# A change to a kernel

A Trainium2 kernel in raw Bass. Each change is traced through the code before it is run; then its result is given, and at the end why.

## The inputs

From the reference program:

~~~python
D_MODEL = 2048
BATCH = 1
SEQ = 512
DEPTH = 1
DEC_BATCH = 1
DEC_SEQ = 32
PAST_LEN = 128
CHUNK = 64
EPS = 1e-6
NEG = -1e30
GLA_HEADS = 4
GLA_DK = D_MODEL // 2 // GLA_HEADS
GLA_DV = D_MODEL // GLA_HEADS
GLA_GATE_RANK = 16
GLA_TAU = 16.0
SWA_HEADS = 16
SWA_KV_HEADS = 4
SWA_GROUP = SWA_HEADS // SWA_KV_HEADS
SWA_HEAD_DIM = 64
SWA_WINDOW = 128
SWA_BACK_CHUNKS = SWA_WINDOW // CHUNK
N_MEM = 256
MEM_HEADS = 4
MEM_HEAD_DIM = 256
REL_BUCKETS = 32
REL_MAX_DIST = 128
PEER_HEADS = 8
PEER_N_KEYS = 128
PEER_N_EXPERTS = PEER_N_KEYS * PEER_N_KEYS
PEER_QDIM = 256
PEER_TOPK = 16
PEER_BLOCK = 128
IN_SIZES = (GLA_HEADS * GLA_DK, GLA_HEADS * GLA_DK, GLA_HEADS * GLA_DV, GLA_HEADS * GLA_DV, GLA_GATE_RANK,
            SWA_HEADS * SWA_HEAD_DIM, SWA_KV_HEADS * SWA_HEAD_DIM, SWA_KV_HEADS * SWA_HEAD_DIM,
            MEM_HEADS * MEM_HEAD_DIM, 3 * D_MODEL)
IN_TOTAL = sum(IN_SIZES)
kernel_name = 'hybrid_stream_gla_swa_mem_peer'
~~~

The reference program's inputs, by name, type and shape:

~~~text
x_prompt: float32 [1, 512, 2048]
x_sample: float32 [1, 32, 2048]
mem_prompt: float32 [1, 256, 2048]
cache_mem_k: float32 [1, 1, 256, 4, 256]
cache_mem_v: float32 [1, 1, 256, 4, 256]
cache_swa_k: float32 [1, 1, 128, 4, 64]
cache_swa_v: float32 [1, 1, 128, 4, 64]
state_gla: float32 [1, 1, 4, 256, 512]
g_mix: float32 [1, 2048]
w_in: float32 [1, 2048, 14864]
w_gla_a2: float32 [1, 16, 1024]
b_gla_a: float32 [1, 1024]
g_gla_o: float32 [1, 512]
w_gla_o: float32 [1, 2048, 2048]
swa_sinks: float32 [1, 16]
w_swa_o: float32 [1, 1024, 2048]
g_mem: float32 [1, 2048]
w_mem_kv: float32 [1, 2048, 2048]
w_mem_o: float32 [1, 1024, 2048]
w_out: float32 [1, 2048, 2048]
rel_table: float32 [32, 16]
g_ffn: float32 [1, 2048]
w_peer_q: float32 [1, 2048, 2048]
g_peer_q: float32 [1, 256]
peer_keys: float32 [1, 8, 2, 128, 128]
peer_u: float32 [1, 16384, 2048]
peer_v: float32 [1, 16384, 2048]
g_final: float32 [2048]
~~~

## The kernel

This version passes the check below. Parts that the changes do not touch are left out, as marked.

~~~python
import math
from contextlib import ExitStack
import numpy as np
import concourse.bass as bass
from concourse import mybir
F32 = mybir.dt.float32
F32R = mybir.dt.float32r
U32 = mybir.dt.uint32
ALU = mybir.AluOpType
ACT = mybir.ActivationFunctionType
AX_X = mybir.AxisListType.X
P = 128
D_MODEL = 2048
KD = D_MODEL // P
SEQ, DEC_SEQ = 512, 32
T = SEQ + DEC_SEQ
HALF = T // 2
HALVES = ((0, HALF), (HALF, HALF))
N_MEM = 256
EPS = 1e-6
CHUNK = 64
N_CHUNKS = SEQ // CHUNK
BLOCKS = [(c * CHUNK, CHUNK) for c in range(N_CHUNKS)] + [(SEQ, DEC_SEQ)]
GLA_HEADS, GLA_DK, GLA_DV, GLA_RANK, GLA_TAU = 4, 256, 512, 16, 16.0
SWA_HEADS, SWA_KV, SWA_GROUP, SWA_HD, SWA_WINDOW = 16, 4, 4, 64, 128
BAND = SWA_WINDOW + CHUNK
MEM_HEADS, MEM_HD = 4, 256
REL_BUCKETS, REL_MAX_DIST = 32, 128
PEER_HEADS, N_KEYS, PEER_HD, TOPK = 8, 128, 256, 16
PIECE_K = 8
PIECE = PIECE_K * P
RING = 4
MEM_BLOCKS = 2 * MEM_HEADS * MEM_HD // P
# ... lines 34 to 41 left out
PIECES_MEM = MEM_BLOCKS * 2
# ... lines 43 to 47 left out
AT_MEM = 0
AT_IN = AT_MEM + PIECES_MEM
# ... lines 50 to 73 left out
C_ALL = C_EPS + 1
G_MIX, G_MEM, G_FFN, G_FINAL, G_GLA, G_PEER, G_ALL = 0, 16, 32, 48, 64, 68, 70
class Steps:
    def __init__(self, sem, names):
        self.sem, self.names, self.next = sem, list(names), 0
# ... lines 79 to 84 left out
def needed(value):
    return not isinstance(value, int) or value > 0
WAITED = {}
def held(engine):
    engine.sem_inc(WAITED[engine.engine], 1)
def rounds(engine, n, body):
    body(0)
    if n > 1:
        with engine.Fori(1, n) as q:
            body(q)
def row(ap, i):
    if isinstance(i, int):
        return ap[i]
    names = " ".join("abcd"[:ap.ndim - 1])
    return ap[bass.ds(i, 1)].rearrange(f"o {names} -> (o {names.split()[0]}) {' '.join(names.split()[1:])}")
def row_of(x, k):
    return x[:, k, :] if isinstance(k, int) else x[:, bass.ds(k, 1), :].rearrange("p o t -> p (o t)")
class Core:
    def __init__(self, nc, ctx, io):
        self.nc, self.io = nc, io
        self.ps = ctx.enter_context(nc.psum_tensor("ps", [P, 8, 512], F32))
# ... lines 106 to 108 left out
        self.const = ctx.enter_context(nc.sbuf_tensor("const_sb", [P, C_ALL], F32))
        self.gain = ctx.enter_context(nc.sbuf_tensor("gain_sb", [P, G_ALL], F32))
        sem = lambda name: ctx.enter_context(nc.semaphore(name))
# ... lines 112 to 114 left out
        self.piece_used = sem("piece_used")
        self.const_loaded = sem("const_loaded")
        for engine in (nc.sync, nc.gpsimd, nc.tensor, nc.scalar, nc.vector):
            WAITED[engine.engine] = sem(f"waited_{engine.engine}".replace(".", "_"))
        self.ctx = ctx
        self.ident = self.const[:, C_IDENT:C_IDENT + P]
        self.ones = self.const[:, C_ONES:C_ONES + P]
        self.eps = self.const[:, C_EPS:C_EPS + 1]
    def sem(self, name):
        return self.ctx.enter_context(self.nc.semaphore(name))
# ... lines 125 to 137 left out
    def load_piece(self, sp, slot, i):
        if needed(i - RING + 1):
            sp.wait_ge(self.split_done, i - RING + 1)
        held(sp)
        sp.dma_start(self.raw[:, slot, :], row(self.io["weights"], i)).then_inc(self.raw_loaded[slot], 16)
    def load_pieces(self, sp, a, b):
        self._pieces(sp, a, min(b, N_PIECES), lambda slot, i, turn: self.load_piece(sp, slot, i))
    def split_piece(self, pool, slot, i, turn):
        if needed(i - RING + 1):
            pool.wait_ge(self.piece_used, i - RING + 1)
        pool.wait_ge(self.raw_loaded[slot], 16 * (turn + 1))
        held(pool)
        pool.tensor_scalar(self.whi[:, slot, :], self.raw[:, slot, :], 1.0, 1.0, ALU.mult,
                           ALU.mult).then_inc(self.hi_done, 1)
        pool.wait_ge(self.hi_done, i + 1)
        held(pool)
        pool.tensor_tensor(self.wlo[:, slot, :], self.raw[:, slot, :],
                           self.whi[:, slot, :].bitcast(F32), ALU.subtract).then_inc(self.split_done, 1)
    def split_pieces(self, pool, a, b):
        self._pieces(pool, a, min(b, N_PIECES), lambda slot, i, turn: self.split_piece(pool, slot, i, turn))
    def use_piece(self, pe, slot, i, blocks):
        pe.wait_ge(self.split_done, i + 1)
        held(pe)
        for kk, (accs, his, los, first, last, *more) in enumerate(blocks):
# ... lines 162 to 167 left out
            for acc, x in zip(accs, his):
                pe.matmul(acc, hi, x, start=first, stop=False)
            for acc, x in zip(accs, los):
                pe.matmul(acc, hi, x, start=False, stop=False)
            for acc, x in zip(accs, his):
                mm = pe.matmul(acc, lo, x, start=False, stop=last)
            if done:
                mm.then_inc(done, 1)
        mm.then_inc(self.piece_used, 1)
    def acc(self, buf, halves=HALVES):
        return [self.ps[:, 2 * buf + h, 0:n] for h, (_, n) in enumerate(halves)]
    def acc_view(self, buf, rows=P):
        return self.ps[0:rows, 2 * buf:2 * buf + 2, 0:HALF]
def halves_of(x):
    return x.rearrange("p (h t) -> p h t", h=2)
def parts(x, k, halves=HALVES):
    return [x[:, k, t0:t0 + n] for t0, n in halves]
class Norm:
    def __init__(self, core, ctx, name, x, n_chunks, n, gain_at, hi, lo, bank, x_ready, x_value=16):
        nc = core.nc
        sb = lambda s, shape: ctx.enter_context(nc.sbuf_tensor(f"{name}_{s}", shape, F32))
        self.core, self.x, self.n_chunks, self.n, self.gain_at = core, x, n_chunks, n, gain_at
# ... lines 190 to 196 stand in the diff
        self.scaled, self.hi_ready = core.sem(f"{name}_scaled"), core.sem(f"{name}_hi_ready")
        self.lo_ready = core.sem(f"{name}_lo_ready")
        h = n // 2
        self.sum = [core.ps[:, bank + j, 0:h] for j in range(2)]
        self.sum_view = core.ps[:, bank:bank + 2, 0:h]
        self.halves = ((0, h), (h, h))
    def scalar(self, act):
        for k in range(self.n_chunks):
            act.wait_ge(self.x_ready, self.x_value(k))
            if needed(k - 1):
                act.wait_ge(self.sq_used, k - 1)
            act.activation(self.sq[:, k % 2, :], self.x[:, k, :], ACT.Square).then_inc(self.sq_ready, 1)
        self.root(act)
        self.copies(act)
    def root(self, act):
        act.wait_ge(self.sq_used, self.n_chunks)
        act.activation(self.std[:, :].rearrange("p (h t) -> p h t", h=2), self.sum_view, ACT.Sqrt,
# ... lines 214 to 221 stand in the diff
    def add_square(self, pe, k, slot, first, last):
        pe.wait_ge(self.sq_ready, k + 1)
        held(pe)
        for out, (t0, n) in zip(self.sum, self.halves):
            mm = pe.matmul(out, self.core.ones, self.sq[:, slot, t0:t0 + n], start=first, stop=last)
        mm.then_inc(self.sq_used, 1)
    def vector(self, dve, out=None):
        self.invert(dve)
        self.scale(dve, out)
    def invert(self, dve):
        dve.wait_ge(self.std_ready, 1)
# ... lines 233 to 259 stand in the diff
        self.pieces = pieces
        self.ready, self.stored = core.sem(f"{name}_ready"), core.sem(f"{name}_stored")
    def stage(self, ctx, name):
        self.out = ctx.enter_context(self.core.nc.sbuf_tensor(f"{name}_beside", [P, T], F32))
    def piece(self, pe, n, phase, piece):
        if piece == 0 and needed(n):
            pe.wait_ge(self.ready, n)
            held(pe)
        self.core.use_piece(pe, (self.at + self.pieces * phase + piece) % RING,
                            self.pieces * n + (self.at + piece), [
            (self.core.acc(3), parts(self.hi, k), parts(self.lo, k), k == 0, k == PIECE_K * self.pieces - 1)
            for k in range(PIECE_K * piece, PIECE_K * (piece + 1))])
    def tensor(self, pe, n, phase):
        for piece in range(self.pieces):
            self.piece(pe, n, phase, piece)
    def scalar(self, act, n):
        if needed(n):
            act.wait_ge(self.stored, 16 * n)
            held(act)
        act.wait_ge(self.core.piece_used, self.pieces * n + (self.at + self.pieces))
        held(act)
        act.activation(halves_of(self.out[:, :]), self.core.acc_view(3), self.func).then_inc(self.ready, 1)
        act.wait_ge(self.ready, n + 1)
        held(act)
# ... lines 284 to 387 stand in the diff
            core.split_pieces(pool, AT_IN + RING, AT_LATER + RING)
        def one_block(pe, b, u, in_round):
            if needed(b - 3):
                pe.wait_ge(out_ready, b - 3)
            held(pe)
            for piece in range(2):
                starts = isinstance(b, int) and b == 0
                core.use_piece(pe, (AT_IN + 2 * in_round + piece) % RING, 2 * b + (AT_IN + piece), [
                    (core.acc(u), parts(hi, k), parts(lo, k), k == 0, k == KD - 1,
                     (norm.lo_ready, k + 1) if starts else None, None)
                    for k in range(PIECE_K * piece, PIECE_K * (piece + 1))])
        @block.tensor
        def _(pe):
            one_block(pe, 0, 3, 0)
            def body(q):
                for u in range(4):
                    one_block(pe, 4 * q + (u + 1), u, u + 1)
# ... lines 405 to 411 stand in the diff
                act.wait_ge(core.piece_used, 2 * b + (AT_IN + 2))
                held(act)
                act.activation(halves_of(stage[:, u, :]), core.acc_view(u), func).then_inc(out_ready, 1)
                act.wait_ge(out_ready, b + 1)
                held(act)
                act.dma_start(row(io["proj"], b), stage[:, u, :]).then_inc(stored[u], 16)
            def some(func):
                def body(q):
                    for u in range(4):
                        one(4 * q + (u + 1), u, q + (u == 3), func)
                return body
            one(0, 3, 0, ACT.Copy)
            rounds(act, plain, some(ACT.Copy))
            with act.Fori(plain, plain + gates) as q:
# ... lines 426 to 434 stand in the diff
    ps, ident = core.ps, core.ident
    with ExitStack() as ctx:
        sb = lambda name, shape: ctx.enter_context(nc.sbuf_tensor(f"gla_sb_{name}", shape, F32))
        a_low, a2, bias = sb("a_low", [GLA_RANK, T]), sb("a2", [GLA_RANK, GLA_DK]), sb("bias", [P, KC])
        q, k = sb("q", [P, KC, T]), sb("k", [P, KC, T])
        v, r = sb("v", [P, VC, T]), sb("r", [P, VC, T])
        z = sb("z", [P, KC, T])
        z_abs, z_min = sb("z_abs", [P, KC, T]), sb("z_min", [P, KC, T])
        z_exp = z_log = rest = e_rest = z_abs
        loga, cum = z_min, sb("cum", [P, KC, T])
# ... lines 445 to 453 left out
        ssq, std, inv = sb("ssq", [CHUNK, NB]), sb("std", [CHUNK, NB]), sb("inv", [CHUNK, NB])
        silu, o_tok = r, v_tok
        squares = z_min
        hi = ctx.enter_context(nc.sbuf_tensor("gla_side_hi", [P, PIECE_K, T], F32R))
        lo = ctx.enter_context(nc.sbuf_tensor("gla_side_lo", [P, PIECE_K, T], F32R))
        side_loaded, side_hi, side_lo = core.sem("gla_side_loaded"), core.sem("gla_side_hi"), core.sem("gla_side_lo")
        side = Beside(core, "gla_side", hi, lo, AT_MERGE, ACT.Copy, io["branches"], pieces=1)
# ... lines 461 to 470 left out
        act_s = Steps(core.sem("gla_act"), ["abs", "exp", "log"] + [f"v{b}" for b in range(V_FIRST)]
                      + ["e_pos", "e_neg"] + [f"v{b}" for b in range(V_FIRST, NB)] + ["e_rest"] + pairs
                      + [s + b for b in blocks for s in ("sq", "std", "o")] + ["sq_s", "std_s", "o_s", "silu"])
        dve_s = Steps(core.sem("gla_dve"), ["z0", "z1", "min", "loga", "cum0", "cum1", "rest", "rest_s", "q_dec",
# ... lines 475 to 487 left out
        block = ctx.enter_context(nc.Block())
# ... lines 489 to 493 left out
        def _(sp):
            sp.dma_start(a_low[:, :], io["proj"][B_GA, 0:GLA_RANK, :]).then_inc(low_loaded, 16)
            def head(h):
# ... lines 497 to 503 left out
                sp.dma_start(bias[:, :], cols(io["gla_bias"], KC, h)).then_inc(small_loaded, 16)
# ... lines 505 to 532 left out
            sp.wait_ge(core.piece_used, AT_MERGE + KD)
# ... lines 534 to 539 left out
        def _(pool):
            core.split_pieces(pool, AT_MERGE + RING, AT_GLA_OUT + RING)
# ... lines 542 to 639 left out
        def _(act):
            def head(h):
# ... lines 642 to 647 left out
                act.activation(z_exp[:, :, :], z_abs[:, :, :], ACT.Exp, scale=-1.0).then_inc(*act_s.did("exp"))
                act.wait_ge(act_s.sem, act_s.at("exp", h))
                held(act)
                act.activation(z_log[:, :, :], z_exp[:, :, :], ACT.Ln, bias=1.0).then_inc(*act_s.did("log"))
                side.scalar(act, SIDE * h + 1)
                def copy_values(some_blocks):
                    for b in some_blocks:
# ... lines 655 to 657 left out
                        act.activation(v_tok[0:w, b, :], ps[0:w, 4 + b % 2, :], ACT.Copy).then_inc(*act_s.did(f"v{b}"))
# ... lines 659 to 661 left out
                act.activation(e_pos[:, :, :], cum[:, :, :], ACT.Exp, scale=1.0 / GLA_TAU).then_inc(*act_s.did("e_pos"))
                act.activation(e_neg[:, :, :], cum[:, :, :], ACT.Exp, scale=-1.0 / GLA_TAU).then_inc(*act_s.did("e_neg"))
# ... lines 664 to 666 left out
                act.activation(e_rest[:, :, :], rest[:, :, :], ACT.Exp, scale=1.0 / GLA_TAU).then_inc(*act_s.did("e_rest"))
                side.scalar(act, SIDE * h + 2)
                for n, name in enumerate(pairs):
# ... lines 670 to 673 left out
                    act.activation(k_tok[0:w, 2 * n:2 * n + n_b, :],
                                             ps[0:w, bank, 0:n_b * GLA_DK].rearrange("p (b k) -> p b k", b=n_b),
                                             ACT.Copy).then_inc(*act_s.did(name))
                side.scalar(act, SIDE * h + 3)
                for b, (t0, w) in enumerate(BLOCKS):
# ... lines 679 to 681 left out
                    act.activation(squares[0:w, 0, 0:GLA_DV], o, ACT.Square,
                                   accum_out=ssq[0:w, b:b + 1]).then_inc(*act_s.did(name_of("sq", b)))
                    act.wait_ge(act_s.sem, act_s.at(name_of("sq", b), h))
                    held(act)
                    act.activation(std[0:w, b:b + 1], ssq[0:w, b:b + 1], ACT.Sqrt, bias=core.eps[0:w],
                                   scale=1.0 / GLA_DV).then_inc(*act_s.did(name_of("std", b)))
                    act.wait_ge(dve_s.sem, dve_s.at(name_of("inv", b), h))
                    held(act)
                    act.activation(o_tok[0:w, b, :], o, ACT.Copy,
                                   scale=inv[0:w, b:b + 1]).then_inc(*act_s.did(name_of("o", b)))
# ... lines 692 to 698 left out
                act.dma_start(row(io["state_prompt"], h), state[:, 0, :, :]).then_inc(stored, 16)
                act.dma_start(row(io["state_sample"], h), state_out[:, :, :]).then_inc(stored, 16)
# ... lines 701 to 703 left out
            def split(branch):
                act.wait_ge(side_loaded, 16 * (branch + 1))
                act.activation(hi[:, :, :], lo[:, :, :].bitcast(F32), ACT.Copy).then_inc(side_hi, 1)
# ... lines 707 to 710 left out
        def _(dve):
            dve.memset(att[:, :], 0.0).then_inc(att_cleared, 1)
            dve.memset(att_s[:, :], 0.0).then_inc(att_cleared, 1)
            def head(h):
# ... lines 715 to 726 left out
                dve.tensor_tensor(loga[:, :, :], z_min[:, :, :], z_log[:, :, :], ALU.subtract).then_inc(*dve_s.did("loga"))
                dve.wait_ge(dve_s.sem, dve_s.at("loga", h))
                held(dve)
                for c in range(KC):
                    dve.tensor_tensor_scan(cum[:, c, :], core.const[:, C_KEEP:C_KEEP + T], loga[:, c, :],
                                                     0.0, ALU.mult, ALU.add).then_inc(*dve_s.did(f"cum{c}"))
                dve.wait_ge(dve_s.sem, dve_s.at("cum1", h))
                held(dve)
                for name, t0, n_b, w in (("rest", 0, N_CHUNKS, CHUNK), ("rest_s", SEQ, 1, DEC_SEQ)):
                    split = lambda x: x[:, :, t0:t0 + n_b * w].rearrange("p c (b t) -> p (c b) t", b=n_b) \
                        if n_b == 1 else x[:, :, t0:t0 + n_b * w].rearrange("p c (b t) -> p c b t", b=n_b)
                    last = split(cum)[..., w - 1:w]
# ... lines 739 to 790 left out
                for c in range(VC):
                    gain = core.gain[:, G_GLA + c:G_GLA + c + 1]
                    dve.scalar_tensor_tensor(out[:, c, SEQ:T], ps[:, 5, c * DEC_SEQ:(c + 1) * DEC_SEQ], gain,
                                             silu[:, c, SEQ:T], ALU.mult, ALU.mult)
                    last = dve.scalar_tensor_tensor(out[:, c, 0:SEQ], ps[:, c, 0:SEQ], gain,
                                                    silu[:, c, 0:SEQ], ALU.mult, ALU.mult)
                last.then_inc(*dve_s.did("out"))
            def invert(b, h):
                w = BLOCKS[b][1]
                dve.wait_ge(act_s.sem, act_s.at(name_of("std", b), h))
                held(dve)
                dve.reciprocal(inv[0:w, b:b + 1], std[0:w, b:b + 1]).then_inc(*dve_s.did(name_of("inv", b)))
# ... lines 803 to 810 left out
def stage_swa(core, later):
    nc, io = core.nc, core.io
    ps, ident = core.ps, core.ident
    NB = len(BLOCKS)
    N_REL = BAND + CHUNK - 1
    with ExitStack() as ctx:
        sb = lambda name, shape: ctx.enter_context(nc.sbuf_tensor(f"swa_sb_{name}", shape, F32))
        table, buckets = sb("table", [REL_BUCKETS, SWA_HEADS]), sb("buckets", [REL_BUCKETS, N_REL])
        rows = sb("rows", [SWA_HEADS, N_REL])
        bias = sb("bias", [P, SWA_KV * 2, BAND])
# ... lines 821 to 828 left out
        neg_max, total, inv = sb("neg_max", [P, 2, 2]), sb("total", [P, 2, 2]), sb("inv", [P, 2, 2])
# ... lines 830 to 832 left out
        sem = lambda name: core.sem(f"swa_{name}")
# ... lines 834 to 857 left out
        block = ctx.enter_context(nc.Block())
# ... lines 859 to 883 left out
        def _(pool):
            core.split_pieces(pool, AT_LATER + RING, AT_LATER_MEM + RING)
# ... lines 886 to 1090 left out
def stage_memory(core, later):
    nc, io = core.nc, core.io
    ps, ident = core.ps, core.ident
    TILES = [(t0, P) for t0 in range(0, SEQ, P)] + [(SEQ, DEC_SEQ)]
    NT, KC, MC = len(TILES), MEM_HD // P, N_MEM // P
    with ExitStack() as ctx:
        sb = lambda name, shape: ctx.enter_context(nc.sbuf_tensor(f"ma_sb_{name}", shape, F32))
# ... lines 1098 to 1102 left out
        total, inv = sb("total", [P, 2]), sb("inv", [P, 2])
        o = sb("o", [P, KC, T])
        sem = lambda name: core.sem(f"ma_{name}")
# ... lines 1106 to 1120 left out
        block = ctx.enter_context(nc.Block())
        scale = MEM_HD ** -0.5
# ... lines 1123 to 1127 left out
        def _(sp):
            core.load_pieces(sp, AT_LATER_MEM + RING, AT_MERGE + RING)
        @block.gpsimd
        def _(pool):
            core.split_pieces(pool, AT_LATER_MEM + RING, AT_MERGE + RING)
# ... lines 1133 to 1195 left out
        def _(act):
            def exps(u, h):
# ... lines 1198 to 1202 left out
                act.activation(p[0:n, u % 2, :], ps[0:n, u % 2, 0:N_MEM], ACT.Exp,
                                         bias=neg_max[0:n, u % 2:u % 2 + 1], scale=scale,
# ... lines 1205 to 1287 left out
        self.loaded = [core.sem(f"{name}_loaded{s}") for s in range(KD // self.N)]
        self.hi_ready, self.lo_ready = core.sem(f"{name}_hi_ready"), core.sem(f"{name}_lo_ready")
        self.hi, self.lo, self.source = hi, lo, source.rearrange("b p t -> p b t")
    def sync(self, sp):
        for s, loaded in enumerate(self.loaded):
            chunks = slice(s * self.N, (s + 1) * self.N)
            sp.dma_start(self.lo[:, chunks, :].bitcast(F32), self.source[:, chunks, :]).then_inc(loaded, 16)
    def scalar(self, act):
        for k in range(KD):
            act.wait_ge(self.loaded[k // self.N], 16)
            act.activation(self.hi[:, k, :], self.lo[:, k, :].bitcast(F32), ACT.Copy).then_inc(self.hi_ready, 1)
    def vector(self, dve):
        for k in range(KD):
            dve.wait_ge(self.hi_ready, k + 1)
            dve.tensor_tensor(self.lo[:, k, :], self.lo[:, k, :].bitcast(F32), self.hi[:, k, :].bitcast(F32),
                              ALU.subtract).then_inc(self.lo_ready, 1)
def stage_merge(core, merged_hi, merged_lo):
    nc, io = core.nc, core.io
    with ExitStack() as ctx:
        hi = ctx.enter_context(nc.sbuf_tensor("br_hi", [P, KD, T], F32R))
        lo = ctx.enter_context(nc.sbuf_tensor("br_lo", [P, KD, T], F32R))
# ... lines 1309 to 1311 left out
        part = ctx.enter_context(nc.sbuf_tensor("br_part", [P, 2, T], F32))
        load = SplitLoad(core, "br", hi, lo, io["gla_out"])
        loaded = [core.sem(f"br_terms_loaded{b}") for b in range(3)]
        split = core.sem("br_merged_hi")
        dve_s = Steps(core.sem("br_dve"), ["y1", "y2", "y0", "sum1", "sum2", "rest"])
        block = ctx.enter_context(nc.Block())
        @block.sync
        def _(sp):
            load.sync(sp)
            core.load_pieces(sp, AT_GLA_OUT + RING, AT_OUT + RING)
        @block.gpsimd
        def _(pool):
            core.split_pieces(pool, AT_GLA_OUT + RING, AT_OUT + RING)
        @block.tensor
        def _(pe):
            def body(q):
                for u in range(2):
                    j = 2 * q + u
                    if needed(q):
                        pe.wait_ge(dve_s.sem, dve_s.at("y0", j - 2))
                        held(pe)
                    for piece in range(2):
                        starts = isinstance(j, int) and j == 0
                        core.use_piece(pe, (AT_GLA_OUT + 2 * u + piece) % RING, 4 * q + (AT_GLA_OUT + 2 * u + piece), [
                            (core.acc(u), parts(hi, k), parts(lo, k), k == 0, k == KD - 1,
                             (load.lo_ready, k + 1) if starts else None, None)
                            for k in range(PIECE_K * piece, PIECE_K * (piece + 1))])
            rounds(pe, KD // 2, body)
        @block.scalar
        def _(act):
            load.scalar(act)
            def body(q):
                for u in range(2):
                    j = 2 * q + u
                    for b in range(3):
                        if needed(j):
                            act.wait_ge(dve_s.sem, dve_s.at(f"y{b}", j - 1))
                        held(act)
                        act.dma_start(gate[:, b, :], row(io["proj"], j + (B_GATE + KD * b))).then_inc(loaded[b], 16)
                        if b:
                            act.dma_start(other[:, b - 1, :], row(io["branches"], j + KD * (b - 1))
                                          ).then_inc(loaded[b], 16)
                    act.wait_ge(dve_s.sem, dve_s.at("sum2", j))
                    held(act)
                    act.activation(row_of(merged_hi, j), m[:, :], ACT.Copy).then_inc(split, 1)
            rounds(act, KD // 2, body)
        @block.vector
        def _(dve):
            load.vector(dve)
            def body(q):
# ... lines 1362 to 1372 left out
                        dve.wait_ge(dve_s.sem, dve_s.at("rest", j - 1))
# ... lines 1374 to 1389 left out
def stage_output_and_query(core, hi, lo):
    nc, io = core.nc, core.io
    with ExitStack() as ctx:
        x = ctx.enter_context(nc.sbuf_tensor("oq_x", [P, KD, T], F32))
        stage = ctx.enter_context(nc.sbuf_tensor("oq_stage", [P, 4, T], F32))
        x_loaded, added = core.sem("oq_x_loaded"), core.sem("oq_added")
# ... lines 1396 to 1398 left out
        norm = Norm(core, ctx, "ffn", x, KD, T, G_FFN, hi, lo, 6, added, lambda k: k + 1)
        block = ctx.enter_context(nc.Block())
        rows = lambda name: io[name].rearrange("b p t -> p b t")
        @block.sync
        def _(sp):
            sp.dma_start(x[:, :, :], io["x"]).then_inc(x_loaded, 16)
            core.load_pieces(sp, AT_OUT + RING, AT_UP + RING)
        @block.gpsimd
        def _(pool):
            core.split_pieces(pool, AT_OUT + RING, AT_UP + RING)
        def blocks(pe, first_piece, accs, read, between):
            def body(q):
                for u in range(4):
                    b = 4 * q + u
                    if needed(b - (accs - 1)):
                        pe.wait_ge(read, b - (accs - 1))
                    held(pe)
                    for piece in range(2):
                        i = first_piece + 2 * u + piece
                        starts = accs == 4 and isinstance(b, int) and b == 0
                        core.use_piece(pe, i % RING, i + 8 * q, [
                            (core.acc(u % accs), parts(hi, k), parts(lo, k), k == 0, k == KD - 1,
                             (norm.lo_ready, k + 1) if starts else None, None)
                            for k in range(PIECE_K * piece, PIECE_K * (piece + 1))])
                    between(q, u)
            rounds(pe, KD // 4, body)
        @block.tensor
        def _(pe):
            def square(q, u):
                if isinstance(q, int) and q == 0 and u < 2:
                    return
                norm.add_square(pe, 4 * q + (u - 2), u % 2, isinstance(q, int) and q == 0 and u == 2, False)
            blocks(pe, AT_OUT, 2, added, square)
            for k in (KD - 2, KD - 1):
                norm.add_square(pe, k, k % 2, False, k == KD - 1)
            blocks(pe, AT_PQ, 4, out_ready, lambda q, u: None)
        @block.scalar
        def _(act):
# ... lines 1437 to 1439 left out
            def body(q):
                for u in range(4):
                    b = 4 * q + u
                    if needed(16 * q):
                        act.wait_ge(stored[u], 16 * q)
                    act.wait_ge(core.piece_used, AT_PQ + 2 * b + 2)
                    held(act)
                    act.activation(halves_of(stage[:, u, :]), core.acc_view(u), ACT.Copy).then_inc(out_ready, 1)
                    act.wait_ge(out_ready, b + 1)
                    held(act)
                    act.dma_start(row(io["peer_q"], b), stage[:, u, :]).then_inc(stored[u], 16)
# ... lines 1451 to 1455 left out
        def _(dve):
            dve.wait_ge(x_loaded, 16)
            for b in range(KD):
                dve.wait_ge(core.piece_used, AT_OUT + 2 * b + 2)
                held(dve)
                dve.tensor_tensor(halves_of(x[:, b, :]), core.acc_view(b % 2), halves_of(x[:, b, :]),
                                  ALU.add).then_inc(added, 1)
            norm.vector(dve)
TILES = [(0, P), (P, P), (2 * P, P), (TD, SPARSE), (3 * P, TD - 3 * P)]
NT = len(TILES)
SPARSE_TILE, SHORT = 3, TD - 3 * P
class Up:
    def __init__(self, core, ctx, hi, lo):
        self.core, self.hi, self.lo = core, hi, lo
# ... lines 1470 to 1472 left out
    def piece(self, pe, n, phase, piece):
# ... lines 1474 to 1480 left out
    def tensor(self, pe, n, phase):
        for piece in range(2):
            self.piece(pe, n, phase, piece)
    def scalar(self, act, pair, parity):
        n = 2 * pair + parity
        if needed(pair):
            act.wait_ge(self.stored[parity], 16 * pair)
            held(act)
        act.wait_ge(self.core.piece_used, 2 * n + (AT_UP + 2))
        held(act)
        act.activation(self.out[:, parity, :], self.core.ps[:, 6 + parity, 0:TD], ACT.Gelu).then_inc(self.ready, 1)
        act.wait_ge(self.ready, n + 1)
        held(act)
        act.dma_start(row(self.core.io["up"], n), self.out[:, parity, :]).then_inc(self.stored[parity], 16)
# ... lines 1495 to 1497 left out
        sb = lambda name, shape, dt=F32: ctx.enter_context(nc.sbuf_tensor(f"sp_{name}", shape, dt))
        self.core = core
# ... lines 1500 to 1502 left out
        self.x_ready, self.dotted = core.sem("sp_x_ready"), core.sem("sp_dotted")
# ... lines 1504 to 1531 left out
def stage_select(core, up, sparse):
    nc, io = core.nc, core.io
    ps = core.ps
    KC = PEER_HD // P
    K2 = TOPK * TOPK
    with ExitStack() as ctx:
        sb = lambda name, shape, dt=F32: ctx.enter_context(nc.sbuf_tensor(f"sel_sb_{name}", shape, dt))
        q, qn, sq = sb("q", [P, KC, T]), sb("qn", [P, KC, T]), sb("sq", [P, KC, T])
        std, rstd = sb("std", [P, T]), sb("rstd", [P, T])
# ... lines 1541 to 1549 left out
        total, inv = sb("total", [P, NT]), sb("inv", [P, NT])
        chosen = sb("chosen", [P, NT, 3, SLOTS])
        turned = sparse.turned
        sem = lambda name: core.sem(f"sel_{name}")
# ... lines 1554 to 1560 left out
        block = ctx.enter_context(nc.Block())
        iota16 = core.const[:, C_IOTA16:C_IOTA16 + TOPK]
        @block.sync
        def _(sp):
            core.load_pieces(sp, AT_UP + RING, AT_UP_GATES + RING)
        @block.gpsimd
        def _(pool):
            core.split_pieces(pool, AT_UP + RING, AT_UP_GATES + RING)
# ... lines 1569 to 1571 left out
                pe.wait_ge(act_s.sem, act_s.at("sq", h))
# ... lines 1573 to 1601 left out
        def _(act):
# ... lines 1603 to 1606 left out
            def head(h, last=False):
# ... lines 1608 to 1612 left out
                act.activation(halves_of(std[:, :]), core.acc_view(0), ACT.Sqrt, bias=core.eps,
                                         scale=1.0 / PEER_HD).then_inc(*act_s.did("std"))
# ... lines 1615 to 1638 left out
        def _(dve):
# ... lines 1640 to 1642 left out
            def head(h):
                dve.wait_ge(act_s.sem, act_s.at("std", h))
# ... lines 1645 to 1648 left out
                dve.wait_ge(dve_s.sem, dve_s.at("rstd", h))
# ... lines 1650 to 1677 left out
                shape = [P, NT, TOPK, TOPK]
# ... lines 1679 to 1706 left out
                dve.tensor_scalar(rank_i[:, 0], best_i[:, :, :], 4, None, ALU.logical_shift_right).then_inc(*dve_s.did("row"))
# ... lines 1708 to 1736 left out
                dve.tensor_reduce(total[:, :], e[:, :, :], AX_X, ALU.add).then_inc(*dve_s.did("total"))
                dve.wait_ge(dve_s.sem, dve_s.at("total", h))
# ... lines 1739 to 1749 left out
def stage_gates(core, up, sparse, hi, lo):
    nc, io = core.nc, core.io
    ps = core.ps
# ... lines 1753 to 1756 left out
    with ExitStack() as ctx:
        sb = lambda name, shape, dt=F32: ctx.enter_context(nc.sbuf_tensor(f"g_sb_{name}", shape, dt))
# ... lines 1759 to 1762 left out
        sem = lambda name: core.sem(f"g_{name}")
        hot, product, copied, ident_ready = sem("hot"), sem("product"), sem("copied"), sem("ident_ready")
        stored = [sem(f"stored{s}") for s in range(2)]
        block = ctx.enter_context(nc.Block())
        iota = core.const[:, C_IOTA:C_IOTA + N_KEYS]
        @block.sync
        def _(sp):
            core.load_pieces(sp, AT_UP_GATES + RING, AT_DOWN + RING)
        @block.gpsimd
        def _(pool):
            s = 0
            for n, i in enumerate(range(AT_UP_GATES + RING, AT_DOWN + RING)):
                while s < SLOTS and 6 * (s - GATHERS) <= 5 * n:
                    sparse.gather(pool, "u", buf, s, sparse.dotted)
                    s += 1
                core.split_piece(pool, i % RING, i, i // RING)
            while s < SLOTS:
                sparse.gather(pool, "u", buf, s, sparse.dotted)
                s += 1
# ... lines 1782 to 1854 left out
def stage_experts(core, sparse):
    nc, io = core.nc, core.io
    ps = core.ps
    LAST = N_SETS - 1
    SPARSE_SETS = -(-SLOTS // DOWN_SLOTS)
    with ExitStack() as ctx:
        sb = lambda name, shape, dt=F32: ctx.enter_context(nc.sbuf_tensor(f"ex_{name}", shape, dt))
# ... lines 1862 to 1867 left out
        sem = lambda name: core.sem(f"ex_{name}")
# ... lines 1869 to 1874 left out
        norm = Norm(core, ctx, "last", y, KD, T, G_FINAL, None, None, 0, added,
                    lambda k: KD * LAST + k + 1)
        block = ctx.enter_context(nc.Block())
# ... lines 1878 to 1882 left out
        def _(sp):
            core.load_pieces(sp, AT_DOWN + RING, N_PIECES)
        @block.gpsimd
        def _(pool):
            s = 0
            for i in range(AT_DOWN + RING, N_PIECES):
                while s < SLOTS and (s < GATHERS or add_piece(s - GATHERS) + 2 <= i - AT_DOWN - RING):
                    sparse.gather(pool, "v", buf, s, sparse.summed)
                    s += 1
                core.split_piece(pool, i % RING, i, i // RING)
# ... lines 1893 to 1958 left out
        def _(dve):
# ... lines 1960 to 1968 left out
            def rest(G, c):
                dve.wait_ge(hi_done, VSET * G + c + 1)
                dve.tensor_tensor(c_lo[:, VSET * (G % 2) + c, :], c_all[:, c, :],
                                  c_hi[:, VSET * (G % 2) + c, :].bitcast(F32), ALU.subtract).then_inc(lo_done, 1)
# ... lines 1973 to 2004 left out
def stage_attention(core):
    with ExitStack() as ctx:
        hi = ctx.enter_context(core.nc.sbuf_tensor("h_hi", [P, KD, T], F32R))
        lo = ctx.enter_context(core.nc.sbuf_tensor("h_lo", [P, KD, T], F32R))
        with ExitStack() as norm_ctx:
            norm = Norm(core, norm_ctx, "in", None, KD, T, G_MIX, hi, lo, 4, core.sem("in_x_loaded"))
# ... lines 2011 to 2016 left out
def stage_peer(core):
    with ExitStack() as kept:
        sparse = Sparse(core, kept)
        with ExitStack() as ctx:
            hi = ctx.enter_context(core.nc.sbuf_tensor("h2_hi", [P, KD, T], F32R))
            lo = ctx.enter_context(core.nc.sbuf_tensor("h2_lo", [P, KD, T], F32R))
# ... lines 2023 to 2031 left out
    io = {name: nc.dram_tensor(name, shape, F32, kind="ExternalInput").ap() for name, shape in shapes.items()}
# ... lines 2033 to 2043 left out
        for name, shape in some.items():
            io[name] = nc.dram_tensor(name, shape, F32, kind=kind).ap()
    with ExitStack() as ctx:
        core = Core(nc, ctx, io)
# ... lines 2048 to 2055 left out
def weight_pieces(w_mem_kv, w_in, w_gla_o, w_swa_o, w_mem_o, w_out, w_peer_q, peer_u, peer_v):
# ... lines 2057 to 2059 left out
    gq, gk, gv, gr, ga, sq, sk, sv, mq, gates = np.split(w_in, np.cumsum(sizes)[:-1], axis=1)
# ... lines 2061 to 2098 left out
def kernel(x_prompt, x_sample, mem_prompt, cache_mem_k, cache_mem_v, cache_swa_k, cache_swa_v, state_gla,
# ... lines 2100 to 2131 left out
    kv = r["mem_kv"].reshape(2, MEM_HEADS * MEM_HD, N_MEM).transpose(0, 2, 1)
    kv = kv.reshape(2, 1, 1, N_MEM, MEM_HEADS, MEM_HD)
# ... lines 2134 to 2140 left out
~~~

## The check

Each version is built for the chip and then run in the instruction-level simulator with its race detector on. The run must end, and the outputs must be finite and agree with the reference within bounds. A version can fail by a data race, a semaphore race, a deadlock, NaN or inf, wrong values, a read of memory that it has not written, or a refusal by the build. The simulator fills memory that was never written with NaN and refuses most reads of bytes that still belong to an earlier tile.

## Change 1, to the kernel above

~~~diff
--- before.py
+++ after.py
@@ -190,7 +190,6 @@
         self.hi, self.lo = hi, lo
         self.sq, self.std, self.rstd = sb("sq", [P, 2, n]), sb("std", [P, n]), sb("rstd", [P, n])
         self.tmp = sb("tmp", [P, 2, n])
-        self.four_ready = None
         self.x_ready, self.x_value = x_ready, x_value if callable(x_value) else lambda k: x_value
         self.sq_ready, self.sq_used = core.sem(f"{name}_sq_ready"), core.sem(f"{name}_sq_used")
         self.std_ready, self.rstd_ready = core.sem(f"{name}_std_ready"), core.sem(f"{name}_rstd_ready")
@@ -214,8 +213,10 @@
                        bias=self.core.eps, scale=1.0 / (self.n_chunks * P)).then_inc(self.std_ready, 1)
     def copies(self, act):
         for k in range(self.n_chunks if self.hi is not None else 0):
-            act.wait_ge(self.scaled, k + 1)
-            act.activation(self.hi[:, k, :], self.tmp[:, k % 2, :], ACT.Copy).then_inc(self.hi_ready, 1)
+            self.copy(act, k)
+    def copy(self, act, k):
+        act.wait_ge(self.scaled, k + 1)
+        act.activation(self.hi[:, k, :], self.tmp[:, k % 2, :], ACT.Copy).then_inc(self.hi_ready, 1)
     def tensor(self, pe):
         for k in range(self.n_chunks):
             self.add_square(pe, k, k % 2, k == 0, k == self.n_chunks - 1)
@@ -233,27 +234,27 @@
         dve.reciprocal(self.rstd[:, :], self.std[:, :]).then_inc(self.rstd_ready, 1)
     def scale(self, dve, out=None):
         dve.wait_ge(self.rstd_ready, 1)
-        g = lambda k: self.core.gain[:, self.gain_at + k:self.gain_at + k + 1]
-        def rest(k):
-            dve.wait_ge(self.hi_ready, k + 1)
-            dve.tensor_tensor(self.lo[:, k, :], self.tmp[:, k % 2, :], self.hi[:, k, :].bitcast(F32),
-                              ALU.subtract).then_inc(self.lo_ready, 1)
         for k in range(self.n_chunks):
-            if self.four_ready and k % 4 == 0:
-                dve.wait_ge(self.four_ready[k // 4], 16)
-            if out is None:
-                if needed(k - 1):
-                    dve.wait_ge(self.lo_ready, k - 1)
             if out is not None:
-                dve.scalar_tensor_tensor(out[:, k, :], self.x[:, k, :], g(k), self.rstd[:, :], ALU.mult,
+                dve.scalar_tensor_tensor(out[:, k, :], self.x[:, k, :], self.gain_of(k), self.rstd[:, :], ALU.mult,
                                          ALU.mult).then_inc(self.scaled, 1)
                 continue
-            dve.scalar_tensor_tensor(self.tmp[:, k % 2, :], self.x[:, k, :], g(k), self.rstd[:, :],
-                                     ALU.mult, ALU.mult).then_inc(self.scaled, 1)
-            if k:
-                rest(k - 1)
+            self.scale_one(dve, k, self.x[:, k, :])
         if out is None:
-            rest(self.n_chunks - 1)
+            self.rest(dve, self.n_chunks - 1)
+    def gain_of(self, k):
+        return self.core.gain[:, self.gain_at + k:self.gain_at + k + 1]
+    def scale_one(self, dve, k, x):
+        if needed(k - 1):
+            dve.wait_ge(self.lo_ready, k - 1)
+        dve.scalar_tensor_tensor(self.tmp[:, k % 2, :], x, self.gain_of(k), self.rstd[:, :],
+                                 ALU.mult, ALU.mult).then_inc(self.scaled, 1)
+        if k:
+            self.rest(dve, k - 1)
+    def rest(self, dve, k):
+        dve.wait_ge(self.hi_ready, k + 1)
+        dve.tensor_tensor(self.lo[:, k, :], self.tmp[:, k % 2, :], self.hi[:, k, :].bitcast(F32),
+                          ALU.subtract).then_inc(self.lo_ready, 1)
 class Beside:
     def __init__(self, core, name, hi, lo, at, func, to, pieces=2):
         self.core, self.hi, self.lo, self.at, self.func, self.to = core, hi, lo, at, func, to
@@ -284,104 +285,132 @@
         act.dma_start(row(self.to, n), self.out[:, :]).then_inc(self.stored, 16)
 def stage_memory_kv(core, x_norm):
     nc, io = core.nc, core.io
-    halves = ((0, P), (P, P))
+    FOUR, SCALED_FROM, PER_BLOCK = 4, 6, 2
     with ExitStack() as ctx:
-        x = ctx.enter_context(nc.sbuf_tensor("mem_x", [P, KD, N_MEM], F32))
-        hi = ctx.enter_context(nc.sbuf_tensor("mem_hi", [P, KD, N_MEM], F32R))
-        lo = ctx.enter_context(nc.sbuf_tensor("mem_lo", [P, KD, N_MEM], F32R))
-        kv = ctx.enter_context(nc.sbuf_tensor("mem_kv_stage", [P, 2, N_MEM], F32))
-        x_part = ctx.enter_context(nc.sbuf_tensor("x_part", [P, 2, 4, T], F32))
-        x_loaded = core.sem("mem_x_loaded")
-        kv_ready = core.sem("mem_kv_ready")
-        kv_stored = [core.sem(f"mem_kv_stored{s}") for s in range(2)]
-        norm = Norm(core, ctx, "mem", x, KD, N_MEM, G_MEM, hi, lo, 6, x_loaded)
+        sb = lambda name, shape, dt=F32: ctx.enter_context(nc.sbuf_tensor(f"mem_{name}", shape, dt))
+        x = sb("x", [P, KD, N_MEM])
+        hi, lo = sb("hi", [P, KD, N_MEM], F32R), sb("lo", [P, KD, N_MEM], F32R)
+        sq, std, rstd = sb("sq", [P, 2, N_MEM]), sb("std", [P, N_MEM]), sb("rstd", [P, N_MEM])
+        kv = sb("kv_stage", [P, 2, N_MEM])
+        x_part = sb("x_part", [P, 2 * FOUR, T])
+        sem = lambda name: core.sem(f"mem_{name}")
+        x_loaded, gain_loaded = [sem(f"x_loaded{n}") for n in range(KD // FOUR)], sem("gain_loaded")
+        sq_ready, sq_used, std_ready, rstd_ready = sem("sq_ready"), sem("sq_used"), sem("std_ready"), sem("rstd_ready")
+        hi_ready, lo_ready, kv_ready = sem("hi_ready"), sem("lo_ready"), sem("kv_ready")
+        kv_stored = [sem(f"kv_stored{u}") for u in range(2)]
+        x_part_loaded = [sem(f"x_part_loaded{u}") for u in range(2)]
+        gain = lambda k: core.gain[:, G_MEM + k:G_MEM + k + 1]
+        total = core.ps[:, 6, 0:N_MEM]
+        product = lambda b: core.ps[:, 2 * (b % 2), 0:N_MEM]
         block = ctx.enter_context(nc.Block())
-        turns = MEM_BLOCKS // 4
         @block.sync
         def _(sp):
-            sp.dma_start(x[:, :, :], io["mem"]).then_inc(x_loaded, 16)
-            sp.dma_start(core.const[:, :], io["const"]).then_inc(core.const_loaded, 16)
-            sp.dma_start(core.gain[:, :], io["gain"]).then_inc(core.const_loaded, 16)
-            core.load_pieces(sp, AT_MEM, AT_IN + RING)
+            part = lambda n: slice(FOUR * n, FOUR * n + FOUR)
+            sp.dma_start(core.gain[:, :], io["gain"]).then_inc(gain_loaded, 16)
+            for n, loaded in enumerate(x_loaded):
+                sp.dma_start(x[:, part(n), :], io["mem"][:, part(n), :]).then_inc(loaded, 16)
+                core.load_piece(sp, n, AT_MEM + n)
+                if n == 1:
+                    sp.dma_start(core.const[:, :], io["const"]).then_inc(core.const_loaded, 16)
+            core.load_pieces(sp, AT_MEM + RING, AT_IN + RING)
         @block.gpsimd
         def _(pool):
             core.split_pieces(pool, AT_MEM, AT_IN + RING)
         @block.tensor
         def _(pe):
-            pe.wait_ge(core.const_loaded, 32)
-            norm.tensor(pe)
-            def body(q):
-                starts = isinstance(q, int) and q == 0
-                for u in range(4):
-                    b = 4 * q + u
-                    if needed(b - 1):
-                        pe.wait_ge(kv_ready, b - 1)
-                    held(pe)
-                    acc = [core.ps[:, 2 * (u % 2), 0:N_MEM]]
-                    for piece in range(2):
-                        i = AT_MEM + 2 * u + piece
-                        core.use_piece(pe, i % RING, i + 8 * q, [
-                            (acc, [hi[:, k, :]], [lo[:, k, :]], k == 0, k == KD - 1,
-                             (norm.lo_ready, k + 1) if starts and u == 0 else None, None)
-                            for k in range(PIECE_K * piece, PIECE_K * (piece + 1))])
-                    if not (starts and u == 0):
-                        x_norm.add_square(pe, b - 1, (u + 1) % 2, starts and u == 1, False)
-            rounds(pe, turns, body)
-            x_norm.add_square(pe, KD - 1, 1, False, True)
+            for b in range(MEM_BLOCKS):
+                if needed(b - 1):
+                    pe.wait_ge(kv_ready, b - 1)
+                for piece in range(2):
+                    i = AT_MEM + 2 * b + piece
+                    core.use_piece(pe, i % RING, i, [
+                        ([product(b)], [hi[:, k, :]], [lo[:, k, :]], k == 0, k == KD - 1,
+                         (lo_ready, k + 1) if b == 0 else None, None)
+                        for k in range(PIECE_K * piece, PIECE_K * (piece + 1))])
+                if b == 0:
+                    pe.wait_ge(core.const_loaded, 16)
+                    for k in range(KD):
+                        pe.wait_ge(sq_ready, k + 1)
+                        pe.matmul(total, core.ones, sq[:, k % 2, :], start=(k == 0),
+                                  stop=(k == KD - 1)).then_inc(sq_used, 1)
+                elif b <= KD // FOUR:
+                    for k in range(FOUR * (b - 1), FOUR * b):
+                        x_norm.add_square(pe, k, k % 2, k == 0, k == KD - 1)
         @block.scalar
         def _(act):
-            act.wait_ge(core.const_loaded, 32)
-            norm.scalar(act)
-            def load_x(q):
-                act.dma_start(x_part[:, q % 2, :, :], io["x"][:, 4 * q:4 * q + 4, :]).then_inc(x_norm.x_ready, 16)
-            def body(q, last=False):
-                for u in range(4):
-                    b = 4 * q + u
-                    if needed(16 * (2 * q + u // 2)):
-                        act.wait_ge(kv_stored[u % 2], 16 * (2 * q + u // 2))
-                    act.wait_ge(core.piece_used, AT_MEM + 2 * b + 2)
-                    held(act)
-                    act.activation(kv[:, u % 2, :], core.ps[:, 2 * (u % 2), 0:N_MEM], ACT.Copy).then_inc(kv_ready, 1)
-                    act.wait_ge(kv_ready, b + 1)
-                    held(act)
-                    act.dma_start(row(io["mem_kv"], b), kv[:, u % 2, :]).then_inc(kv_stored[u % 2], 16)
-                    if u == 0:
-                        act.wait_ge(x_norm.x_ready, 16 * (q + 1))
-                        held(act)
-                        if needed(q):
-                            act.wait_ge(x_norm.sq_ready, 4 * q)
-                        if not last:
-                            load_x(q + 1)
-                    if needed(b - 1):
-                        act.wait_ge(x_norm.sq_used, b - 1)
-                        held(act)
-                    act.activation(x_norm.sq[:, u % 2, :], x_part[:, q % 2, u, :], ACT.Square
-                                   ).then_inc(x_norm.sq_ready, 1)
+            def load_x(n):
+                act.dma_start(x_part[:, FOUR * (n % 2):FOUR * (n % 2) + FOUR, :],
+                              io["x"][:, FOUR * (n % 4):FOUR * (n % 4) + FOUR, :]).then_inc(x_part_loaded[n % 2], 16)
             load_x(0)
-            for q in range(turns):
-                body(q, last=q == turns - 1)
-            x_norm.root(act)
+            load_x(1)
+            act.wait_ge(gain_loaded, 16)
+            for k in range(KD):
+                act.wait_ge(x_loaded[k // FOUR], 16)
+                act.activation(hi[:, k, :], x[:, k, :], ACT.Copy, scale=gain(k)).then_inc(hi_ready, 1)
+            for k in range(KD):
+                if needed(k - 1):
+                    act.wait_ge(sq_used, k - 1)
+                act.activation(sq[:, k % 2, :], x[:, k, :], ACT.Square).then_inc(sq_ready, 1)
+            act.wait_ge(core.const_loaded, 16)
+            act.wait_ge(sq_used, KD)
+            act.activation(std[:, :], total, ACT.Sqrt, bias=core.eps,
+                           scale=1.0 / D_MODEL).then_inc(std_ready, 1)
+            for b in range(MEM_BLOCKS):
+                if b < KD // FOUR:
+                    act.wait_ge(x_part_loaded[b % 2], 16 * (b // 2 + 1))
+                    for k in range(FOUR * b, FOUR * b + FOUR):
+                        if needed(k - 1):
+                            act.wait_ge(x_norm.sq_used, k - 1)
+                        act.activation(x_norm.sq[:, k % 2, :], x_part[:, k % (2 * FOUR), :], ACT.Square
+                                       ).then_inc(x_norm.sq_ready, 1)
+                    act.wait_ge(x_norm.sq_ready, FOUR * b + FOUR)
+                    load_x(b + 2)
+                act.wait_ge(kv_ready, b + 1)
+                act.dma_start(row(io["mem_kv"], b), kv[:, b % 2, :]).then_inc(kv_stored[b % 2], 16)
+                if b == SCALED_FROM - 1:
+                    x_norm.root(act)
+                if b >= SCALED_FROM:
+                    for k in range(PER_BLOCK * (b - SCALED_FROM), min(PER_BLOCK * (b - SCALED_FROM + 1), KD)):
+                        x_norm.copy(act, k)
+                        if k in (3, 7):
+                            act.wait_ge(x_norm.scaled, k + 1)
+                            load_x(6 + k // FOUR)
             for u in range(2):
-                act.wait_ge(kv_stored[u], 16 * 2 * turns)
+                act.wait_ge(kv_stored[u], 16 * MEM_BLOCKS // 2)
         @block.vector
         def _(dve):
-            dve.wait_ge(core.const_loaded, 32)
-            norm.vector(dve)
-            x_norm.invert(dve)
+            dve.wait_ge(gain_loaded, 16)
+            for k in range(KD):
+                dve.wait_ge(hi_ready, k + 1)
+                dve.scalar_tensor_tensor(lo[:, k, :], x[:, k, :], gain(k), hi[:, k, :].bitcast(F32), ALU.mult,
+                                         ALU.subtract).then_inc(lo_ready, 1)
+            dve.wait_ge(std_ready, 1)
+            dve.reciprocal(rstd[:, :], std[:, :]).then_inc(rstd_ready, 1)
+            dve.wait_ge(rstd_ready, 1)
+            for b in range(MEM_BLOCKS):
+                if needed(b // 2):
+                    dve.wait_ge(kv_stored[b % 2], 16 * (b // 2))
+                dve.wait_ge(core.piece_used, AT_MEM + 2 * b + 2)
+                dve.tensor_tensor(kv[:, b % 2, :], product(b), rstd[:, :], ALU.mult).then_inc(kv_ready, 1)
+                if b == SCALED_FROM - 1:
+                    x_norm.invert(dve)
+                    dve.wait_ge(x_norm.rstd_ready, 1)
+                if b >= SCALED_FROM:
+                    for k in range(PER_BLOCK * (b - SCALED_FROM), min(PER_BLOCK * (b - SCALED_FROM + 1), KD)):
+                        n = KD // FOUR + k // FOUR
+                        dve.wait_ge(x_part_loaded[n % 2], 16 * (n // 2 + 1))
+                        x_norm.scale_one(dve, k, x_part[:, k % (2 * FOUR), :])
+            x_norm.rest(dve, KD - 1)
 def stage_input_projection(core, hi, lo, norm):
     nc, io = core.nc, core.io
     with ExitStack() as ctx:
         stage = ctx.enter_context(nc.sbuf_tensor("in_stage", [P, 4, T], F32))
-        norm.x = ctx.enter_context(nc.sbuf_tensor("in_x", [P, KD, T], F32))
-        norm.four_ready = [core.sem(f"in_x_four_loaded{n}") for n in range(KD // 4)]
         out_ready = core.sem("proj_ready")
         stored = [core.sem(f"proj_stored{s}") for s in range(4)]
         block = ctx.enter_context(nc.Block())
         plain, gates = (B_GATE - 1) // 4, (IN_BLOCKS - LATER - B_GATE) // 4
         @block.sync
         def _(sp):
-            for n, loaded in enumerate(norm.four_ready):
-                sp.dma_start(norm.x[:, 4 * n:4 * n + 4, :], io["x"][:, 4 * n:4 * n + 4, :]).then_inc(loaded, 16)
             core.load_pieces(sp, AT_IN + RING, AT_LATER + RING)
         @block.gpsimd
         def _(pool):
@@ -405,7 +434,6 @@
             rounds(pe, plain + gates, body)
         @block.scalar
         def _(act):
-            norm.copies(act)
             def one(b, u, before, func):
                 if needed(before):
                     act.wait_ge(stored[u], 16 * before)
@@ -426,9 +454,6 @@
                 some(ACT.Sigmoid)(q)
             for u in range(4):
                 act.wait_ge(stored[u], 16 * (plain + gates + (u == 3)))
-        @block.vector
-        def _(dve):
-            norm.scale(dve)
 def stage_gla(core):
     nc, io = core.nc, core.io
     KC, VC, NB = GLA_DK // P, GLA_DV // P, len(BLOCKS)
~~~

### Trace

1. Hunks in order.
 - `Norm.__init__`: `four_ready` is dropped.
 - `copies` now calls a new `copy(act, k)`.
 - `scale` is split into `gain_of`, `scale_one` and `rest`; the tile that is scaled becomes an argument.
 - `stage_memory_kv`: touches mem `x`, `hi`, `lo`, `sq`, `std`, `rstd`, `kv`, `x_part` [P, 8, T]; PSUM bank 6 (`total`), banks 0 and 2 (`product`), banks 4 and 5 (x_norm sums); semaphores `x_loaded[4]`, `gain_loaded`, `sq_*`, `std_ready`, `rstd_ready`, `hi_ready`, `lo_ready`, `kv_*`, `x_part_loaded[2]`. `const_loaded` now reaches 16 only.
 - `stage_input_projection`: drops `in_x`, its loads, `norm.copies` and the vector program.

2. SP and Pool. `load_piece(sp, n, AT_MEM + n)` for n = 0..3 uses slots 0..3; `needed(i - RING + 1)` gives at most 0, so nothing waits there. Then pieces 4..35 follow, with 4 waiting on `split_done >= 1`. Pool still splits 0..35 with turn i // RING. The body of `_pieces` is left out, but other stages start it at `AT_X + RING` too, and the load ignores its turn. All four x parts are issued before SP can block.

3. First use of constants. ACT and DVE wait `gain_loaded` 16 before `gain(k)`. PE waits `const_loaded` 16 before `core.ones`, and ACT waits it before `core.eps`. Does any other wait still ask for 32? The two other printed waits on it were removed with this hunk; no remaining printed line asks for 32.

4. hi and lo. ACT waits `x_loaded[k // 4]` and writes `hi = x * gain`; a Copy with a [P, 1] scale also stands at `scale=inv[...]`, and the Trainium skill's page "ScalarE: Activation LUTs" gives scale as an immediate or a per-partition pointer. DVE waits `hi_ready` k+1, which follows the load, and writes x*gain - hi: operands (in0 mult scalar) subtract in1, the right order. PE waits `(lo_ready, k + 1)` on block 0, which covers hi as well. Gain goes by contraction row and is right inside the product; rstd goes by column (token), and `ones` puts the sum on all partitions, so multiplying after the product is algebraically the same. `1.0 / D_MODEL` equals 1/(KD*P).

5. Memory squares. ACT k=0,1 are free; k=2 waits `sq_used >= 1`. PE reaches its squares after block 0's two pieces, which need lo_ready 16 and Pool's `split_done` 1 and 2, and ACT has finished all hi copies before the squares. k=15 waits 14. Then sq_used 16, Sqrt from bank 6, std_ready, reciprocal, rstd_ready 1 and its wait on DVE. That wait matters since the skill's "VectorE: DVE Perf Modes" page says the DRAIN does not make a same-engine read safe; it is present. Does the missing `held` before the `total` matmul expose anything? The `wait_ge` lines precede it on the same sequencer, and `ones` is covered by const_loaded; the Trainium skill does not say more is needed.

6. Product banks. PE block b waits kv_ready b-1 (b=2: 1; b=15: 14), that is, DVE has finished b-2 in the same bank. DVE waits piece_used 2b+2 (block 0: 2, block 15: 32). Banks 0 and 2 have only PE and DVE; 4/5 have PE and then ACT after sq_used 16; 6 has PE and then ACT. No accumulation group shares a bank. `product` is the only PSUM input of the tensor_tensor.

7. kv slots. DVE b=2 waits kv_stored[0] 16, b=15 waits kv_stored[1] 112 = seven stores (1..13). ACT issues store b after kv_ready b+1, so a later store on the same semaphore follows the earlier completion through DVE. Final waits are 16*16//2 = 128 = eight stores each. It balances.

8. x_norm squares and x_part. Could ACT and PE wait on each other? ACT b=0: k=2 needs x_norm.sq_used 1. PE b=1 has no kv wait, runs pieces 2 and 3, then squares 0..3. ACT b=1: k=6 needs 5, from PE b=2, which needs kv_ready 1 from DVE b=0; DVE already has rstd. ACT b=3: k=14 needs 13, from PE b=4, needing kv_ready 3; DVE b=2 needs store 0, issued at ACT b=0. No cycle.
 Loads: n=0,1 first; at b=0..3 n=2..5 go after x_norm.sq_ready 4b+4, so the slots they overwrite have been read. ACT itself waited sem 16*(b//2+1) before each, so no two loads of one semaphore are in flight there.

9. Loads 6 and 7. ACT never waits for loads 4 and 5. Can load 6 race with load 4 on semaphore 0? It is issued after `scaled >= 4`; DVE k=0 waited semaphore 0 >= 16*(4//2+1) = 48, i.e. loads 0, 2, 4, before scaling. Thus load 6 is ordered after load 4 and after reads of slots 0..3. Load 7 after scaled 8 is the same with n=5. DVE k=8 waits 64 and reads slot 0, holding x rows 8..11 (n=6, 6%4=2); k=15 reads slot 7, n=7, rows 12..15. Contents match.

10. Scaling schedule. ACT b=5 stores, then `root`; DVE b=5 has raised kv_ready 6 before `invert`. DVE b=6: k=0 scaled 1, k=1 scaled 2, `rest(0)` waits hi_ready 1; ACT b=6 has kv_ready 7 already and copies 0 and 1. DVE b=7: k=2 waits lo_ready 1, rest(1); k=3 waits lo_ready 2, rest(2) waits hi_ready 3 from ACT b=7, whose kv_ready 8 came before those scales. DVE b=10: k=8 waits load 6, issued at ACT b=7. b=13 handles 14 and 15; b=14 gives range(16,16), b=15 range(18,16), both empty. `rest(15)` after the loop waits hi_ready 16 from ACT b=13. tmp slot k%2 is rewritten only after lo_ready k-1, and that rest itself waited for the ACT copy.

11. Next stage. Of the norm's semaphores PE waits only norm.lo_ready up to 16, already reached. `norm.x` is None, but no printed caller of this norm's `scale` or `scalar` remains; stage_attention's remaining lines are left out, and the Norm object with its tmp is in the outer `norm_ctx`. ScalarE there now touches only stages and acc, after piece_used.

12. Space and semaphores. The memory stage loses the 2 KiB tmp; x_part keeps its size; the input stage loses in_x, 34,816 bytes. Semaphores: 15 earlier (11 for mem, 4 for in_x_four), 16 now. The total is not formable, and one more is a slight risk against the 256 on the core, of which some are reserved. Names `mem_*` no longer clash, as Norm "mem" is gone.

13. Weighing. No fault was met. The riskiest new access is load 6 over x_part slots 0..3 and its shared semaphore, closed by `act.wait_ge(x_norm.scaled, k + 1)` together with DVE's `dve.wait_ge(x_part_loaded[n % 2], 16 * (n // 2 + 1))`. What remains open is left-out code: a const_loaded wait for 32, and the semaphore total. The forecast is that the version passes.

Verdict before the run: it passes the check (chance of passing: 87 in 100).

### Result

The version passed the check. It also gave the right result on a Trainium2 chip.

## Why change 1 passed

A near version failed with a semaphore race:

~~~text
SemaphoreRace: Activation (I-1248) waits for semaphore $113 in_x_loaded >= 16, which can be met by Activation (I-1179) (incremented it to 16) and also by Activation (I-1180) (incremented it to 32): on hardware the wait may pass after either.
~~~

From that version to this one:

~~~diff
--- before.py
+++ after.py
@@ -299,5 +299,5 @@
         hi_ready, lo_ready, kv_ready = sem("hi_ready"), sem("lo_ready"), sem("kv_ready")
         kv_stored = [sem(f"kv_stored{u}") for u in range(2)]
-        x_norm.x = x_part
+        x_part_loaded = [sem(f"x_part_loaded{u}") for u in range(2)]
         gain = lambda k: core.gain[:, G_MEM + k:G_MEM + k + 1]
         total = core.ps[:, 6, 0:N_MEM]
@@ -341,5 +341,5 @@
             def load_x(n):
                 act.dma_start(x_part[:, FOUR * (n % 2):FOUR * (n % 2) + FOUR, :],
-                              io["x"][:, FOUR * (n % 4):FOUR * (n % 4) + FOUR, :]).then_inc(x_norm.x_ready, 16)
+                              io["x"][:, FOUR * (n % 4):FOUR * (n % 4) + FOUR, :]).then_inc(x_part_loaded[n % 2], 16)
             load_x(0)
             load_x(1)
@@ -358,5 +358,5 @@
             for b in range(MEM_BLOCKS):
                 if b < KD // FOUR:
-                    act.wait_ge(x_norm.x_ready, 16 * (b + 1))
+                    act.wait_ge(x_part_loaded[b % 2], 16 * (b // 2 + 1))
                     for k in range(FOUR * b, FOUR * b + FOUR):
                         if needed(k - 1):
@@ -398,5 +398,6 @@
                 if b >= SCALED_FROM:
                     for k in range(PER_BLOCK * (b - SCALED_FROM), min(PER_BLOCK * (b - SCALED_FROM + 1), KD)):
-                        dve.wait_ge(x_norm.x_ready, 16 * (KD // FOUR + k // FOUR + 1))
+                        n = KD // FOUR + k // FOUR
+                        dve.wait_ge(x_part_loaded[n % 2], 16 * (n // 2 + 1))
                         x_norm.scale_one(dve, k, x_part[:, k % (2 * FOUR), :])
             x_norm.rest(dve, KD - 1)
~~~

The likeliest break is `x_part`, a two-half ring that ACT refills while earlier loads may still be in flight. ACT issues `load_x(0)` and `load_x(1)` with no wait between them. In the near version both incremented `x_norm.x_ready`, and the first `act.wait_ge(x_norm.x_ready, 16 * (b + 1))` asked for 16. The message names semaphore in_x_loaded with I-1179 and I-1180, likely those two loads, and I-1248, likely that wait. The rule comes from both the message and the DMA skill page: two DMAs in flight on one semaphore can fill each other's count, so 16 does not say that the first has landed.

Here `.then_inc(x_part_loaded[n % 2], 16)` gives each half its own semaphore. Loads of one half are never in flight together. For n = 2..5 ACT has waited `16 * (b // 2 + 1)` on that semaphore before `load_x(b + 2)`. Loads 6 and 7 rest on `act.wait_ge(x_norm.scaled, k + 1)`: before scaling k = 0, DVE waited `x_part_loaded[0]` at 48, and before k = 4 `x_part_loaded[1]` at 48, so loads 4 and 5 had landed. The same wait orders each refill after DVE's reads of that half.

The trace in hindsight. The forecast was right. Steps 8 and 9 decided it: they show that no two loads of one semaphore overlap, for loads 2 to 5 through ACT's own waits and for 6 and 7 through `scaled`. Step 3 is false at "The two other printed waits on it were removed": three waits for `const_loaded` 32 were removed, on PE, ACT and DVE. Its conclusion stands. The pass settles for this build the open doubts about a left-out wait for 32 and the semaphore total. Step 2 on the body of `_pieces` and step 11 on the other uses of `norm` rested partly on left-out lines.

To carry over. When a load is split into several DMAs issued ahead into a ring, check that each slot in flight that is waited for on its own has its own semaphore, and that every reissue on such a semaphore follows a wait, direct or through another engine, for that semaphore's previous full count.
